# A change to a kernel

A Trainium2 kernel in raw Bass. Each change is traced through the code before it is run; then its result is given, and at the end why.

## The inputs

From the reference program:

~~~python
D_MODEL = 1024
BATCH = 1
SEQ = 512
DEPTH = 2
CONV_CH = D_MODEL // 2
CONV_WIDTH = 31
DIFF_HEADS = 4
DIFF_HEAD_DIM = (D_MODEL // 2) // DIFF_HEADS // 2
DIFF_QK = 2 * DIFF_HEADS * DIFF_HEAD_DIM
DIFF_V = DIFF_HEADS * 2 * DIFF_HEAD_DIM
ROPE_THETA = 500000.0
ROT_DIM = DIFF_HEAD_DIM // 4
GDN_HEADS = 4
GDN_HEAD_DIM = (D_MODEL // 2) // GDN_HEADS
GDN_W = GDN_HEADS * GDN_HEAD_DIM
GDN_CONV = 4
GDN_CHUNK = 64
FOX_HEADS = 4
FOX_HEAD_DIM = (D_MODEL // 2) // FOX_HEADS
FOX_W = FOX_HEADS * FOX_HEAD_DIM
Q_BLOCK = 128
D_FF = ((8 * D_MODEL + 3 * 256 - 1) // (3 * 256)) * 256
EVEN_IN = 2 * CONV_CH + 2 * DIFF_QK + DIFF_V
ODD_IN = 4 * GDN_W + 2 * GDN_HEADS + 3 * FOX_W + FOX_HEADS
MIX_W = CONV_CH + DIFF_V
kernel_name = 'hybrid_conformer_diffattn_gdn_fox'
~~~

The reference program's inputs, by name, type and shape:

~~~text
x: float32 [1, 512, 1024]
mix_norm_w: float32 [2, 1024]
ffn_norm_w: float32 [2, 1024]
final_norm_w: float32 [1024]
w_in_even: float32 [1, 1024, 2560]
conv_w: float32 [1, 31, 512]
conv_b: float32 [1, 512]
conv_ln_w: float32 [1, 512]
conv_ln_b: float32 [1, 512]
lambda_q1: float32 [1, 64]
lambda_k1: float32 [1, 64]
lambda_q2: float32 [1, 64]
lambda_k2: float32 [1, 64]
diff_subln_w: float32 [1, 128]
gdn_conv_w: float32 [1, 4, 1536]
w_in_odd: float32 [1, 1024, 3596]
gdn_a_log: float32 [1, 4]
gdn_dt_bias: float32 [1, 4]
gdn_norm_w: float32 [1, 128]
fox_forget_bias: float32 [1, 4]
w_out: float32 [2, 1024, 1024]
w_gate: float32 [2, 1024, 2816]
w_up: float32 [2, 1024, 2816]
w_down: float32 [2, 2816, 1024]
~~~

## The kernel

This version passes the check below. Parts that the changes do not touch are left out, as marked.

~~~python
import math
import numpy as np
import concourse.bass as bass
from concourse import mybir
P = 128
S = 512
D = 1024
NB = S // P
KD = D // P
FF = 2816
KF = FF // P
H = 4
TAPS, GTAPS = 31, 4
TILE = 1024
BIG = -1.0e30
T_IN0 = 0
T_OUT0 = T_IN0 + 20
T_GU0 = T_OUT0 + KD
T_DN0 = T_GU0 + 2 * KF
T_IN1 = T_DN0 + KF
T_OUT1 = T_IN1 + 29
T_GU1 = T_OUT1 + KD
T_DN1 = T_GU1 + 2 * KF
N_TILES = T_DN1 + KF
# ... lines 25 to 32 left out
HEAD_TILE = 4
RING = 4
RAW = 2
FIRST = 4
WARM = 3
LAST_ADDED = 4
LATE = KF % RING
V_NORM = 0
V_CONVW = 40
V_CONVB = V_CONVW + 4 * TAPS + 4
V_LNW = V_CONVB + 4
V_LNB = V_LNW + 4
V_SUBLN = V_LNB + 4
V_GCONV = V_SUBLN + 1
V_GNORM = V_GCONV + 12 * GTAPS
V_LAM = V_GNORM + 1
V_STACK = V_LAM + 4
V_PICK = V_STACK + 32
V_SPLIT = V_PICK + 16
N_VEC = V_SPLIT + 4
PICK_CUM, PICK_K, PICK_Q, PICK_FORGET = 0, 4, 8, 12
GROUPS, SHIFTS, TAP_STEPS = 4, 4, 8
REPLICATE_AFTER = (13, 19, 23, 24)
UNROLLED = 28
PAD, REP = TAPS - 1, S + 4 * TAP_STEPS - 4
LAG = 6
LEVELS = [1, 2, 4, 8, 16, 32, 64]
def odd_tile(e):
    return T_IN1 + e + (1 if e >= HEAD_TILE else 0)
PE_STEPS, ACT_STEPS, DVE_STEPS, POOL_STEPS = 27, 19, 21, 3
STEP_T0, STEP_Z1, STEP_W, STEP_V, STEP_O, STEP_S, STEP_N, STEP_B = 3, 4, 21, 22, 23, 24, 25, 26
STEP_Z6 = STEP_Z1 + 15
SLOTS = (("g", 0, 0), ("g", 0, 1), ("q", 2), ("q", 3), ("g", 1, 0), ("g", 1, 1), ("q", 4), ("q", 5), ("c", 0), ("g", 2, 0), ("g", 2, 1),
         ("q", 6), ("q", 7), ("g", 3, 0), ("g", 3, 1), ("c", 1), ("c", 2), ("c", 3))
HEAD_SLOTS = (("q", 0), ("q", 1))
QK_TILE_1 = T_IN0 + 5
def slot_tile(n):
    return T_IN0 + 6 + n - sum(s[0] == "c" for s in SLOTS[:n])
def even_order():
    order = []
    order += [("v", 0), ("cw", 0), ("v", 1), ("cw", 1), ("v", 2), ("norm", 0), ("v", 3), ("norm_bc", 0), ("v_evac", 0), ("cw", 2)]
    order += [("qk", (0, part)) for part in range(4)] + [("qk_evac", 0), ("cw", 3)]
    order += [("qk", (1, 0)), ("qk", (1, 1)), ("rope", 0), ("qk", (1, 2)), ("qk", (1, 3)), ("qk_evac", 1)]
    for n, slot in enumerate(SLOTS):
        kind = slot[0]
        last = SLOTS[n - 1] if n else ("q", 1)
        after = [[], [], [], []]
        if last[0] == "q":
            after[0].append(("rope", last[1]))
        if last[0] == "g" and last[2] == 1:
            after[0].append(("gate", last[1]))
        if 3 <= n < 17:
            after[1].append(("diff_t", n - 3))
        if 2 <= n < 17:
            after[1].append(("diff_w", n - 2))
        if last[0] != "c":
            after[1].append(("lo", QK_TILE_1 + RING if not n else slot_tile(n - 1) + RING))
        if 1 <= n < 17:
            after[2].append(("diff_s", n - 1))
            after[3].append(("diff_m", n - 1))
        if n in (6, 10, 14):
            after[2].append(("diff_v", (n - 6) // 4))
        if n == 16:
            after[3] += [("sub_sum", 0), ("sub_ms", 0), ("sub_root", 0), ("sub_rec", 0)]
        if n == 17:
            after[0] += [("diff_t", 14), ("diff_w", 15), ("sub_bc", 0)]
            after[1] += [("sub_mul", 0), ("sub_bc", 1), ("sub_hi", 0)]
            after[2] += [("diff_t", 15), ("sub_mul", 1), ("sub_lo", 0), ("sub_hi", 1), ("sub_bc", 2)]
            after[3] += [("diff_v", 3), ("sub_mul", 2), ("sub_hi", 2), ("sub_lo", 1)]
        for part in range(4):
            if kind == "c":
                order.append(("conv", (slot[1], part)))
            elif kind == "q":
                order.append(("qk", (slot[1], part)))
            else:
                order.append(("val_gate", (n, part)))
            if part < 3 or n < 17:
                order += after[part]
        order.append({"c": ("conv_evac", slot[1]), "q": ("qk_evac", slot[1]), "g": ("gate_evac", n)}[kind])
        if kind == "c" and slot[1]:
            order.append(("ln_add", slot[1]))
        if slot == ("g", 3, 1):
            order.append(("replicate", 2))
        if slot == ("c", 1):
            order.append(("replicate", 3))
    order += after[3]
    order += [("sub_lo", 2), ("ln_sum", 0)] + [("ln_centre", c) for c in range(4)]
    order += [("out_heads", (0, 0, 2)), ("sub_sum", 1), ("out_heads", (0, 2, 3)), ("sub_ms", 1), ("sub_root", 1), ("sub_rec", 1),
              ("ln_sq_add", 1), ("ln_sq_add", 2), ("out_heads", (1, 0, 3)), ("ln_sq_add", 3), ("sub_bc", 3), ("sub_mul", 3), ("sub_hi", 3),
              ("sub_lo", 3), ("ln_var_sum", 0), ("out_heads", (2, 0, 3)), ("ln_var", 0), ("ln_root", 0), ("ln_rec", 0), ("ln_bc", 0),
              ("out_heads", (3, 0, 3))]
    order += [("out_heads", (n, 3, 4)) for n in range(4)]
    for c in range(4):
        order += [("ln_scale", c), ("conv_silu", c)]
        if c:
            order.append(("conv_lo", c - 1))
    return order + [("conv_lo", 3)]
PLAN = ("tktttktatbttattttbtatbtttatabtatbabatabtabtabtatbtabtabtabtatbeeooabeotbeeaoeoebooeeaobeoateebtoaeae"
        "oobaoboabaattbatbabtbatttttaeeoobeotttatebeooattbtteeooabteeooabteoteoeoaeeoaoeebaoeoteaeotbooaeetot"
        "oeoeaoebtoeaeoobaeoeaobtatbeeooaeotbteaeoobeoeaoeeaoeoaeebtoaeeoaoabaoobtttabtbtbtbtbtttbtbtbtbttttb"
        "ttbtppptyppppyyppppyypppyyppy")
def gdn_steps(n):
    return [("gdn", (i, k)) for i in (n, n + 2) for k in range(PE_STEPS) if not (i == NB - 1 and k == STEP_S)]
def odd_streams():
    def fox(n):
        return [(kind, u) for u in range(n, H * NB, 2) for kind in ("fox_s", "fox_m", "fox_p", "fox_t", "fox_w", "fox_v", "fox_y")]
    tiles = []
    for e in range(12, 28):
        tiles += [("tile", (e, part)) for part in range(4)] + [("evac", e)]
        if e >= 24:
            tiles.append(("z_silu", e - 24))
    partial = [("out1", (n, k)) for n in range(RING) for k in range(H)]
    gated = [item for a in range(NB) for item in (("gy", a), ("gy_lo", a))]
    return {"a": gdn_steps(0), "b": gdn_steps(1), "e": fox(0), "o": fox(1), "t": tiles, "k": [("tok", 6), ("tok", 7)], "p": partial, "y": gated}
def odd_order():
    streams = {name: iter(items) for name, items in odd_streams().items()}
    order = [next(streams[name]) for name in PLAN]
    assert all(not list(left) for left in streams.values())
    return order
LAMBDA_INIT = 0.8 - 0.6 * math.exp(-0.3 * 0)
def shape_constants():
# ... lines 154 to 178 left out
def build(nc, x_d, w_d, vec_d, row_d, const_d, rope_d, out_d):
    f32, f32r, i32, bf16 = mybir.dt.float32, mybir.dt.float32r, mybir.dt.int32, mybir.dt.bfloat16
    ALU, ACT, AX = mybir.AluOpType, mybir.ActivationFunctionType, mybir.AxisListType
    DH = 128
    SC_FOX = float(DH) ** -0.5
    SC_DIFF = 0.125
    size = {f32: 4, f32r: 4, bf16: 2}
    def at(name, shape, dt, offset):
        t = nc.alloc_sbuf_tensor_at(name, [P] + list(shape), dt, offset=offset)
        return t, offset + (int(np.prod(shape)) * size[dt] + 31) // 32 * 32
# ... lines 189 to 207 left out
    TOP = 229344
# ... lines 209 to 242 left out
    cacc, q = at("cacc", [4, S], f32, q)
# ... lines 244 to 253 left out
    ub = (ub0, ub1)
# ... lines 255 to 271 left out
    FT, _ = at("FT", [2, NB, P], f32, at_z + 2 * S * 4)
# ... lines 273 to 291 left out
    PS = nc.alloc_psum_tensor("PS", [P, 8, S], f32)
# ... lines 293 to 295 left out
    def over_heads(ap):
        return ap.unsqueeze(1).broadcast_to([P, H, P])
    def per_head(ap):
        return ap.unsqueeze(2).broadcast_to([P, H, P])
    def blk(b):
        return slice(b * P, (b + 1) * P)
    def hd(ps_bank):
        return PS[:, ps_bank].rearrange("p (h c) -> p h c", h=H)
    def fox_out(h, m):
        return AA[:, h, m] if h < H - 1 else last_fox[:, m]
    def vcol(n):
        return vec[:, n:n + 1]
    def conv_bank(c):
        return 2 + SLOTS.index(("c", c)) % 2
    sems = {}
    def sem(name):
        if name not in sems:
            sems[name] = nc.alloc_semaphore(name)
        return sems[name]
    def slot_round(t):
        return t // RING + 1
    def raw_count(t):
        return 16 * (t // RAW + 1 if t < RAW else t // RAW)
    def raw_tile(t):
        return first_raw[:, t - RAW] if RAW <= t < FIRST else raw[:, t % RAW]
    def raw_before(t):
        return t - FIRST if t < FIRST + RAW else t - RAW
    x_loaded = [sem(f"x_loaded{n}") for n in range(5)]
    X_PART = (0, 1, 2, 2, 3, 3, 4, 4)
# ... lines 325 to 338 left out
    UNITS = [(h, i) for h in range(H) for i in range(NB)]
    FINAL = 4
    QK_BANK = [4, 5] + [2 + n % 2 for n, s in enumerate(SLOTS) if s[0] == "q"]
    QK_TILE = [T_IN0 + 4, T_IN0 + 5] + [slot_tile(n) for n, s in enumerate(SLOTS) if s[0] == "q"]
    DIFF_T, DIFF_V = 0, 1
    SUB_BANK, SUB_STAT = (5, 4, 5, 7), (4, 6)
    LN_MEAN, LN_VAR, LN_BC = 4, 5, 4
    SUB_COLS = ((0, 12), (12, 16))
    ROWS_BANK = 7
    TOK_BANK = (4, 5, 4, 5, 4, 5, 6, 7)
# ... lines 349 to 351 left out
    def _(sp):
        def load_x(part):
            n0, n1 = X_PART.index(part), KD - X_PART[::-1].index(part)
            sp.dma_start(xT[:, n0:n1], x_d[:, n0:n1]).then_inc(x_loaded[part], 16)
# ... lines 356 to 368 left out
        def replicate(c):
            sp.wait_ge(sem("gated"), c + 1)
            if c == 1:
                sp.wait_ge(sem("conv_mm"), 1)
            elif c >= 2:
                sp.wait_ge(tile_used, T_OUT0)
            dst = replicas[c]
            for sh in range(SHIFTS):
                for g in range(GROUPS if c < 2 else GROUPS // 2):
                    sp.dma_start(dst[32 * sh:32 * sh + 32, g], ub[c % 2][32 * g:32 * g + 32, sh:sh + REP]).then_inc(sem(f"replicated{c}"), 16)
        for t in range(FIRST, UNROLLED):
            sp.wait_ge(hi_ready[raw_before(t) % RING], slot_round(raw_before(t)))
# ... lines 381 to 387 left out
        with sp.Fori(UNROLLED // RING, N_TILES // RING) as r:
            for j in range(RING):
# ... lines 390 to 393 left out
                src = w_d[bass.ds(r * RING + j, 1)].rearrange("a p c -> (a p) c")
                sp.dma_start(raw[:, j % RAW], src).then_inc(raw_loaded[j % RAW], 16)
        for t in range(N_TILES // RING * RING, N_TILES):
            sp.wait_ge(hi_ready[(t - RAW) % RING], slot_round(t - RAW))
# ... lines 398 to 406 left out
        def lo(t):
            pool.wait_ge(hi_ready[t % RING], slot_round(t))
            if t >= RING:
                pool.wait_ge(tile_used, t - RING + 1)
            nc.gpsimd.tensor_tensor(wring[:, t % RING, 1], raw[:, t % RAW], wring[:, t % RING, 0].bitcast(f32),
                                    ALU.subtract).then_inc(lo_ready[t % RING], 1)
# ... lines 413 to 419 left out
        for kind, a in odd_order():
# ... lines 421 to 434 left out
    def _(act):
        def hi(t):
            if RAW <= t < FIRST:
                act.wait_ge(first_loaded[t - RAW], 16)
            else:
                act.wait_ge(raw_loaded[t % RAW], raw_count(t))
            if t >= RING:
                act.wait_ge(tile_used, t - RING + 1)
            nc.scalar.activation(wring[:, t % RING, 0], raw_tile(t), ACT.Copy).then_inc(hi_ready[t % RING], 1)
        def feed_hi_(s, n):
            nc.scalar.activation(HH[:, n, 0], xT[:, n], ACT.Copy, scale=vcol(V_NORM + KD * s + n)).then_inc(feed_hi, 1)
        def feed_square(s, n):
            if n >= 4 and (s < FINAL or n - 4 <= LAST_ADDED):
                act.wait_ge(ssq_done, 7 * s + max(n - 4, 1))
            elif s:
                act.wait_ge(ssq_done, 7 * s)
            nc.scalar.activation(squares[:, n % 4], xT[:, n], ACT.Square).then_inc(feed_sq, 1)
        def feed(s, n, e0):
            act.wait_ge(evacuated, e0 + n + 1)
            if s < FINAL:
                feed_hi_(s, n)
            feed_square(s, n)
        def norm_root(s):
            act.wait_ge(norm_ms, s + 1)
            nc.scalar.activation(nst[:], nst[:], ACT.Sqrt).then_inc(norm_sqrt, 1)
# ... lines 460 to 501 left out
        def diff_exp(u):
            n = (u % NB + 1) * P
            for m in range(2):
                act.wait_ge(sem("diff_max"), u + 1)
                if u >= 2 and m == 0:
                    act.wait_ge(sem("diff_w"), u - 1)
                nc.scalar.activation(pbuf[:, u % 2, m, 0:n], PS[:, 4 + 2 * (u % 2) + m, 0:n], ACT.Exp,
                                     bias=amax[:, u % 2, m:m + 1],
                                     accum_out=asum[:, u % 2, m:m + 1]).then_inc(sem("diff_exp"), 1)
        def wt_copy(u, sem_t, sem_c, dst, bank, sem_pv):
            h, i = UNITS[u]
            act.wait_ge(sem(sem_t), u + 1)
            if h >= 2 and i == 0:
                act.wait_ge(sem(sem_pv), h - 1)
            nc.scalar.activation(dst[:, h % 2, 0:i + 1, blk(i)],
                                 PS[:, bank, 0:(i + 1) * P].rearrange("p (j c) -> p j c", c=P),
                                 ACT.Copy).then_inc(sem(sem_c), 1)
        for kind, a in even_order():
            if kind == "qk" and a == (0, 0):
                act.wait_ge(sem("masks_loaded"), 16)
                nc.scalar.activation(mask16[:, 0], ident, ACT.Copy).then_inc(sem("mask16"), 1)
                nc.scalar.activation(mask16[:, 1], cmask, ACT.Copy).then_inc(sem("mask16"), 1)
            if kind == "v":
                hi(a + RING)
            elif kind == "norm":
                norm_root(0)
            elif kind == "v_evac":
                act.wait_ge(sem("lam_sum"), 1)
                nc.scalar.activation(lam[:, 4:6], PS[:, 6, 0:2], ACT.Exp).then_inc(sem("lam_exp"), 1)
            elif kind == "qk_evac":
                hi(QK_TILE[a] + RING)
            elif kind == "gate_evac":
                c, m = SLOTS[a][1:]
                hi(slot_tile(a) + RING)
                if m:
                    act.wait_ge(evacuated, slot_tile(a) + 1)
                    nc.scalar.activation(sqb[:, c % 2], sqb[:, c % 2], ACT.Sigmoid).then_inc(sem("gate_sig"), 1)
            elif kind == "conv_evac":
                act.wait_ge(sem("conv_mm"), a + 1)
                nc.scalar.activation(cacc[:, a], PS[:, conv_bank(a)], ACT.Identity, bias=vcol(V_CONVB + a)).then_inc(sem("conv_done"), 1)
            elif kind == "replicate":
                act.wait_ge(sem("gated"), a + 1)
                act.wait_ge(tile_used, T_OUT0)
                for sh in range(SHIFTS):
                    for g in range(GROUPS // 2, GROUPS):
                        nc.scalar.dma_start(replicas[a][32 * sh:32 * sh + 32, g], ub[a % 2][32 * g:32 * g + 32, sh:sh + REP]).then_inc(sem(f"replicated{a}"), 16)
            elif kind == "diff_m":
                diff_exp(a)
            elif kind == "diff_t":
                wt_copy(a, "diff_t", "diff_wt", WT, DIFF_T, "diff_pv")
            elif kind == "diff_v":
                act.wait_ge(sem("diff_pv"), a + 1)
                nc.scalar.activation(oT[:, a], PS[:, DIFF_V], ACT.Copy)
                nc.scalar.activation(osq[:, a], PS[:, DIFF_V], ACT.Square).then_inc(sem("diff_osq"), 1)
            elif kind == "ln_centre":
                act.wait_ge(sem("ln_centred"), a + 1)
                nc.scalar.activation(lnsq[:, a], cacc[:, a], ACT.Square).then_inc(sem("ln_sq"), 1)
            elif kind == "ln_root":
                act.wait_ge(sem("ln_var"), 1)
                nc.scalar.activation(lst[:, 4:8], lst[:, 4:8], ACT.Sqrt).then_inc(sem("ln_root"), 1)
            elif kind == "conv_silu":
                act.wait_ge(sem("ln_scaled"), a + 1)
                nc.scalar.activation(ytmp[:, a], cacc[:, a], ACT.Silu, bias=vcol(V_LNB + a),
                                     scale=vcol(V_LNW + a)).then_inc(sem("y_tmp"), 1)
                act.wait_ge(sem("y_tmp"), a + 1)
                nc.scalar.activation(AA[:, 4 + a, 0], ytmp[:, a], ACT.Copy).then_inc(sem("y_hi"), 1)
# ... lines 568 to 587 left out
        def tok_copy(m):
            act.wait_ge(sem("tok_t"), m + 1)
            nc.scalar.activation((ktok, vtok)[m // 4][:, :, m % 4], PS[:, TOK_BANK[m]].rearrange("p (b c) -> p b c", b=NB),
                                 ACT.Copy).then_inc(sem("tok_ready"), 1)
        for e in range(12):
# ... lines 593 to 600 left out
            act.wait_ge(evacuated, E_IN1 + e + 1)
            nc.scalar.activation(hbuf[:, e % 2], cin[:, 0:S], ACT.Copy, scale=vcol(V_GCONV + GTAPS * e)).then_inc(sem("first_tap"), 1)
            if e == 11:
                tok_copy(5)
# ... lines 605 to 633 left out
        def gdn(i, k):
            st, j = i % 2, i // 2
            X, Y = 4 + 2 * st, 5 + 2 * st
            Zb, Tb, Rb, qe = gbufs[st][0], gbufs[st][1], gbufs[st][2], gbufs[st][5]
            gone = 2 if i == NB - 1 else 0
            def run(pe_step, out, bank, func=ACT.Copy, **kw):
                act.wait_ge(gdn_mm[st], j * PE_STEPS + pe_step + 1)
                nc.scalar.activation(out, bank if type(bank) is not int else hd(bank), func, **kw).then_inc(gdn_act[st], 1)
# ... lines 642 to 668 left out
        def fox_columns(u):
            return (u % NB + 1) * P
        def fox_exp(u):
            n = fox_columns(u)
            act.wait_ge(sem("fox_max"), u + 1)
            nc.scalar.activation(fbuf[:, u % 2, 0:n], PS[:, u % 2, 0:n], ACT.Exp, bias=amax[:, 0, u % 2:u % 2 + 1],
                                 accum_out=asum[:, 0, u % 2:u % 2 + 1]).then_inc(sem("fox_exp"), 1)
        def fox_copy(u):
            n = fox_columns(u)
            act.wait_ge(sem("fox_t"), u + 1)
            nc.scalar.activation(FT[:, u % 2].rearrange("p j c -> p (j c)")[:, 0:n], PS[:, u % 2, 0:n], ACT.Copy).then_inc(sem("fox_wt"), 1)
        def fox_high(u):
            h, i = UNITS[u]
            act.wait_ge(sem("fox_pv"), u + 1)
            nc.scalar.activation(fox_out(h, 0)[:, blk(i)], PS[:, u % 2, 0:P], ACT.Copy).then_inc(sem("fox_hi"), 1)
        for kind, a in odd_order():
# ... lines 685 to 714 left out
    def _(dve):
        V = nc.vector
        seq = [0]
        def link(ins):
            seq[0] += 1
            ins.then_inc(dchain, 1)
            dve.wait_ge(dchain, seq[0])
        def feed_lo(s, n):
            dve.wait_ge(feed_hi, KD * s + n + 1)
            V.scalar_tensor_tensor(HH[:, n, 1], xT[:, n], vcol(V_NORM + KD * s + n), HH[:, n, 0].bitcast(f32),
                                   ALU.mult, ALU.subtract).then_inc(h_ready, 1)
        def add_square(s, n):
            if n == 0:
                return
            dve.wait_ge(feed_sq, KD * s + n + 1)
            if n == 1:
                if s:
                    dve.wait_ge(norm_sum, s)
                V.tensor_tensor(ssq[:], squares[:, 0], squares[:, 1], ALU.add).then_inc(ssq_done, 1)
            else:
                dve.wait_ge(ssq_done, 7 * s + n - 1)
                V.tensor_tensor(ssq[:], ssq[:], squares[:, n % 4], ALU.add).then_inc(ssq_done, 1)
        def norm_rstd_tokens(s, sums):
            dve.wait_ge(norm_sum, s + 1)
            V.tensor_scalar(nst[:], sums, 1.0 / D, 1e-6, ALU.mult, ALU.add).then_inc(norm_ms, 1)
            dve.wait_ge(norm_sqrt, s + 1)
            V.reciprocal(rtok[:], nst[:]).then_inc(norm_tok, 1)
        def norm_copy(s, bank):
            dve.wait_ge(norm_bc, s + 1)
            if s == 0:
                dve.wait_ge(sem("warm_act"), 1)
            V.tensor_copy(rstd[:], PS[:, bank]).then_inc(norm_rstd, 1)
            dve.wait_ge(norm_rstd, s + 1)
        def norm_finish(s, bank):
            norm_rstd_tokens(s, PS[:, bank, 0:NB])
            norm_copy(s, bank)
        def residual(n, e, bank):
            V.tensor_tensor(xT[:, n], xT[:, n], PS[:, bank], ALU.add).then_inc(evacuated, 1)
            dve.wait_ge(evacuated, e + 1)
        def ffn(s, tg, eg, last):
# ... lines 755 to 785 left out
        def lo(t):
            dve.wait_ge(hi_ready[t % RING], slot_round(t))
            V.tensor_tensor(wring[:, t % RING, 1], raw_tile(t), wring[:, t % RING, 0].bitcast(f32),
                            ALU.subtract).then_inc(lo_ready[t % RING], 1)
# ... lines 790 to 804 left out
        def out_proj(s, t0, e0):
            for n in range(KD):
                dve.wait_ge(tile_used, t0 + n + 1)
                residual(n, e0 + n, (e0 + n) % 4)
                if n:
                    feed_lo(s, n - 1)
                    add_square(s, n - 1)
                    lo(t0 + RING + n - 1)
            feed_lo(s, KD - 1)
            add_square(s, KD - 1)
            lo(t0 + RING + KD - 1)
# ... lines 816 to 831 left out
        def rope_finish(j):
            dve.wait_ge(rope_loaded, 16)
            dve.wait_ge(sem("rope_mm"), j + 1)
            dst = qk[:, j // 2 + 4 * (j % 2)]
            V.tensor_tensor(dst, hbuf[:, j % 2], rope[:, 0:S], ALU.mult)
            V.tensor_tensor(sqb[:, j % 2], PS[:, QK_BANK[j]], rope[:, S:2 * S], ALU.mult).then_inc(sem("rope_sin"), 1)
            dve.wait_ge(sem("rope_sin"), j + 1)
            V.tensor_tensor(dst, dst, sqb[:, j % 2], ALU.add).then_inc(sem("qk_ready"), 1)
        def diff_max(u):
            n = (u % NB + 1) * P
            dve.wait_ge(sem("diff_s"), u + 1)
            bank = 4 + 2 * (u % 2)
            V.tensor_reduce(amax[:, u % 2], PS[:, bank:bank + 2, 0:n], AX.X, ALU.max, negate=True).then_inc(sem("diff_max"), 1)
        def diff_combine(u):
            n = (u % NB + 1) * P
            dve.wait_ge(sem("diff_exp"), 2 * u + 2)
            link(V.reciprocal(arec[:, u % 2], asum[:, u % 2]))
            link(V.tensor_scalar(arec[:, u % 2, 1:2], arec[:, u % 2, 1:2], lam[:, 7:8], None, ALU.mult))
            link(V.tensor_scalar(pbuf[:, u % 2, 0, 0:n], pbuf[:, u % 2, 0, 0:n], arec[:, u % 2, 0:1], None, ALU.mult))
            if u >= 2:
                dve.wait_ge(sem("diff_t"), u - 1)
            V.scalar_tensor_tensor(wbuf[:, u % 2, 0:n], pbuf[:, u % 2, 1, 0:n], arec[:, u % 2, 1:2],
                                   pbuf[:, u % 2, 0, 0:n], ALU.mult, ALU.add).then_inc(sem("diff_w"), 1)
        def y_lo(k, chunk, src):
            dve.wait_ge(sem("y_hi"), k)
            V.tensor_tensor(AA[:, chunk, 1], src, AA[:, chunk, 0].bitcast(f32), ALU.subtract).then_inc(y_ready, 1)
        def filter_weights(c):
            some = slice(GROUPS * TAP_STEPS * c, GROUPS * TAP_STEPS * (c + 1))
            n = GROUPS * TAP_STEPS
            w = vec[:, V_CONVW + some.start:V_CONVW + some.stop]
            V.tensor_tensor(cw[:, some], vec[:, V_STACK:V_STACK + 32].unsqueeze(1).broadcast_to([P, n, 32]),
                            w.unsqueeze(2).broadcast_to([P, n, 32]), ALU.mult).then_inc(sem("filter"), 1)
        for kind, a in even_order():
# ... lines 865 to 872 left out
            elif kind == "v_evac":
                dve.wait_ge(sem("lam_exp"), 1)
                link(V.tensor_tensor(lam[:, 6:7], lam[:, 5:6], lam[:, 4:5], ALU.subtract))
                link(V.tensor_scalar(lam[:, 7:8], lam[:, 6:7], -LAMBDA_INIT, None, ALU.add))
                dve.wait_ge(tile_used, 4)
                for b in range(NB):
                    V.tensor_scalar(vtk[:, b], PS[:, b], rtok[:, b:b + 1], None, ALU.mult).then_inc(evacuated, 1)
            elif kind == "qk_evac":
                dve.wait_ge(tile_used, QK_TILE[a] + 1)
                if a >= 2:
                    dve.wait_ge(sem("gated"), {2: 1, 3: 1, 4: 2, 5: 2, 6: 3, 7: 3}[a])
                    dve.wait_ge(sem("qk_ready"), a - 1)
                V.scalar_tensor_tensor(hbuf[:, a % 2], PS[:, QK_BANK[a]], 1.0 if a % 2 else SC_DIFF, rstd[:],
# ... lines 886 to 890 left out
            elif kind == "gate_evac":
                c, m = SLOTS[a][1:]
                dve.wait_ge(tile_used, slot_tile(a) + 1)
                if c:
                    dve.wait_ge(sem("gated"), c)
                dve.wait_ge(sem("qk_ready"), (2, 4, 6, 8)[c])
                V.tensor_tensor((hbuf, sqb)[m][:, c % 2], PS[:, 2 + a % 2], rstd[:], ALU.mult).then_inc(evacuated, 1)
            elif kind == "gate":
                dve.wait_ge(sem("gate_sig"), a + 1)
                if a < 2:
                    dve.wait_ge(sem("pad_zero"), 4)
                else:
                    dve.wait_ge(sem(f"replicated{a - 2}"), 16 * SHIFTS * GROUPS)
                V.tensor_tensor(ub[a % 2][:, PAD:PAD + S], hbuf[:, a % 2], sqb[:, a % 2], ALU.mult).then_inc(sem("gated"), 1)
            elif kind == "rope":
                rope_finish(a)
            elif kind == "diff_m":
                diff_max(a)
            elif kind == "diff_w":
                diff_combine(a)
            elif kind == "ln_add":
                dve.wait_ge(sem("conv_done"), a + 1)
                if a == 1:
                    dve.wait_ge(sem("conv_mm"), 2)
                else:
                    dve.wait_ge(sem("ln_added"), a - 1)
                V.tensor_tensor(ln_total[:], cacc[:, 0] if a == 1 else ln_total[:], cacc[:, a], ALU.add).then_inc(sem("ln_added"), 1)
            elif kind == "ln_sq_add":
                dve.wait_ge(sem("ln_sq"), a + 1)
                if a > 1:
                    dve.wait_ge(sem("ln_sq_added"), a - 1)
                V.tensor_tensor(lnsq[:, 0], lnsq[:, 0], lnsq[:, a], ALU.add).then_inc(sem("ln_sq_added"), 1)
            elif kind == "ln_centre":
                dve.wait_ge(sem("ln_mean_mm"), 1)
                V.scalar_tensor_tensor(cacc[:, a], PS[:, LN_MEAN], -1.0 / 512, cacc[:, a], ALU.mult, ALU.add).then_inc(sem("ln_centred"), 1)
            elif kind == "ln_var":
                dve.wait_ge(sem("ln_var_mm"), 1)
                V.tensor_scalar(lst[:, 4:8], PS[:, LN_VAR, 0:4], 1.0 / 512, 1e-5, ALU.mult, ALU.add).then_inc(sem("ln_var"), 1)
            elif kind == "ln_rec":
                dve.wait_ge(sem("ln_root"), 1)
                V.reciprocal(lst[:, 4:8], lst[:, 4:8]).then_inc(sem("ln_rstd"), 1)
            elif kind == "ln_scale":
                dve.wait_ge(sem("ln_rstd_bc"), 1)
                V.tensor_tensor(cacc[:, a], cacc[:, a], PS[:, LN_BC], ALU.mult).then_inc(sem("ln_scaled"), 1)
            elif kind == "conv_lo":
                y_lo(5 + a, 4 + a, ytmp[:, a])
            elif kind == "sub_ms":
                g = slice(*SUB_COLS[a])
                dve.wait_ge(sem("stat_mm"), a + 1)
                V.tensor_scalar(ost[:, 0, g], PS[:, SUB_STAT[a], g], 1.0 / P, 1e-6, ALU.mult, ALU.add).then_inc(sem("stat_ms"), 1)
                if a == 0:
                    link(V.tensor_scalar(subw[:], vcol(V_SUBLN), 1.0 - LAMBDA_INIT, None, ALU.mult))
            elif kind == "sub_rec":
                g = slice(*SUB_COLS[a])
# ... lines 945 to 958 left out
        def gates_1():
            dve.wait_ge(sem("baf_mm"), 1)
            V.tensor_copy(srow[:], PS[:, 6, 64:76]).then_inc(sem("gate_tmp"), 1)
            V.tensor_copy(baf[:].rearrange("p a b -> p (a b)"), PS[:, 6, 0:48]).then_inc(sem("gate_tmp"), 1)
            dve.wait_ge(sem("gate_tmp"), 2)
            V.tensor_tensor(z8[:, :, 0:4], baf[:, :, 4:8], srow[:, 4:8].unsqueeze(1).broadcast_to([P, NB, 4]), ALU.add)
            link(V.scalar_tensor_tensor(z8[:, :, 4:8], baf[:, :, 8:12], -1.0, srow[:, 8:12].unsqueeze(1).broadcast_to([P, NB, 4]),
                                        ALU.mult, ALU.subtract))
            V.scalar_tensor_tensor(e8[:], z8[:], -1.0, z8[:], ALU.mult, ALU.min).then_inc(sem("gate_args"), 1)
        def gates_2():
            dve.wait_ge(sem("gate_exp"), 3)
            V.tensor_scalar(e8[:], e8[:], 1.0, None, ALU.add).then_inc(sem("gate_one"), 1)
            link(V.tensor_scalar(beta[:], beta[:], 1.0, None, ALU.add))
            link(V.reciprocal(beta[:], beta[:]))
        def gates_3():
            dve.wait_ge(sem("gate_ln"), 1)
            link(V.scalar_tensor_tensor(sp8[:], z8[:], 0.0, e8[:], ALU.max, ALU.add))
            link(V.scalar_tensor_tensor(gtok[:], sp8[:, :, 0:4], -1.0, expa[:].unsqueeze(1).broadcast_to([P, NB, 4]),
                                        ALU.mult, ALU.mult))
            V.tensor_scalar(lftok[:], sp8[:, :, 4:8], -1.0, None, ALU.mult).then_inc(sem("g_ready"), 1)
        def gates_4():
            dve.wait_ge(sem("g_mm"), 1)
            link(V.tensor_copy(scal[:, 0:3].rearrange("p a b c -> p (a b c)"), PS[:, 6, 0:48]))
            V.tensor_tensor(gexp[:, 1], total, cum, ALU.subtract)
            V.tensor_copy(gexp[:, 0], cum)
            V.tensor_copy(gexp[:, 2], total).then_inc(sem("g_sums"), 1)
        def delta_scalars():
            dve.wait_ge(sem("l2_root"), 1)
            link(V.reciprocal(l2s[:], l2s[:]))
            dve.wait_ge(sem("g_exp"), 3)
            V.tensor_scalar(qscal, l2s[:, :, 0:4], SC_FOX, None, ALU.mult)
            link(V.tensor_tensor(kscal[0], l2s[:, :, 4:8], beta[:], ALU.mult))
            V.tensor_tensor(kscal[1], kscal[0], gexp[:, 0], ALU.mult)
            V.tensor_tensor(kscal[2], l2s[:, :, 4:8], gexp[:, 1], ALU.mult).then_inc(sem("gdn_scalars"), 1)
            wanted = scal[:, 1:5].rearrange("p a b c -> p (a b c)")
            link(V.tensor_copy(pairs[:, 0], wanted))
            V.tensor_tensor(pairs[:, 1], wanted, pairs[:, 0].bitcast(f32), ALU.subtract).then_inc(sem("pairs_ready"), 1)
        def spread_rows():
            dve.wait_ge(sem("pairs_t"), 1)
            V.tensor_tensor(rows[:], over_heads(PS[:, ROWS_BANK, 0:P]), per_head(vec[:, V_SPLIT:V_SPLIT + 4]), ALU.mult).then_inc(sem("rows_ready"), 1)
        dve.wait_ge(sem("cin_zero"), 1)
        for e in range(12):
# ... lines 1001 to 1028 left out
            if e == 9:
                gates_4()
                dve.wait_ge(sem("l2_mm"), 8)
                V.tensor_scalar(l2s[:].rearrange("p a b -> p (a b)"), PS[:, 7, 0:32], 1e-6, None, ALU.add).then_inc(sem("l2_ms"), 1)
            if e == 10:
                delta_scalars()
        def gdn(i, k):
            st, j = i % 2, i // 2
            X, Y = 4 + 2 * st, 5 + 2 * st
# ... lines 1038 to 1041 left out
            def product(step):
                dve.wait_ge(gdn_mm[st], j * PE_STEPS + step + 1 - (i == NB - 1 and step > STEP_S))
            if k == 0:
# ... lines 1045 to 1051 left out
                dve.wait_ge(mine, base + 2)
                V.scalar_tensor_tensor(decay, decay, 0.0, over_heads(dmask), ALU.min, ALU.add).then_inc(mine, 1)
            elif k == 1:
                product(1)
# ... lines 1056 to 1075 left out
            elif k == STEP_S:
# ... lines 1077 to 1079 left out
                dve.wait_ge(mine, base + 17)
                V.tensor_tensor(St_b, St_b, hd(Y), ALU.add).then_inc(mine, 1)
            elif k == STEP_N:
                product(k)
                some = slice(4 * i, 4 * i + 4)
                V.tensor_scalar(ost[:, 0, some], PS[:, X, 0:4], 1.0 / P, 1e-6, ALU.mult, ALU.add).then_inc(mine, 1)
                dve.wait_ge(gdn_act[st], j * ACT_STEPS + 19)
                V.reciprocal(ost[:, 1, some], ost[:, 0, some]).then_inc(mine, 1)
            elif k == STEP_B:
                product(k)
                V.scalar_tensor_tensor(qT[:, :, blk(i)], qT[:, :, blk(i)], vcol(V_GNORM), hd(Y), ALU.mult, ALU.mult).then_inc(mine, 1)
        def fox_max(u):
            dve.wait_ge(sem("fox_s"), u + 1)
            V.tensor_reduce(amax[:, 0, u % 2:u % 2 + 1], PS[:, u % 2, 0:(u % NB + 1) * P], AX.X, ALU.max, negate=True).then_inc(sem("fox_max"), 1)
        def fox_scale(u):
            n = (u % NB + 1) * P
            dve.wait_ge(sem("fox_exp"), u + 1)
            link(V.reciprocal(arec[:, 0, u % 2:u % 2 + 1], asum[:, 0, u % 2:u % 2 + 1]))
            V.tensor_scalar(fbuf[:, u % 2, 0:n], fbuf[:, u % 2, 0:n], arec[:, 0, u % 2:u % 2 + 1], None, ALU.mult).then_inc(sem("fox_p"), 1)
        def fox_low(u):
            h, i = UNITS[u]
            dve.wait_ge(sem("fox_hi"), u + 1)
            V.tensor_tensor(fox_out(h, 1)[:, blk(i)], PS[:, u % 2, 0:P], fox_out(h, 0)[:, blk(i)].bitcast(f32), ALU.subtract).then_inc(sem("fox_y"), 1)
        def odd_evac(e):
            dve.wait_ge(tile_used, odd_tile(e) + 1)
            if e == 15:
                for c in range(NB):
                    V.tensor_scalar(vd[:, c], PS[:, c], rtok[:, c:c + 1], None, ALU.mult).then_inc(evacuated, 1)
            elif 16 <= e < 24:
                h, key = (e - 16) // 2, e % 2
                V.scalar_tensor_tensor((kd if key else qd)[:, h], PS[:, 2 + e % 2], 1.0 if key else SC_FOX, rstd[:], ALU.mult, ALU.mult).then_inc(evacuated, 1)
            elif e >= 24:
                dve.wait_ge(sem("fox_pv"), H * NB)
                V.tensor_tensor(zT[:, e - 24], PS[:, 2 + e % 2], rstd[:], ALU.mult).then_inc(evacuated, 1)
# ... lines 1114 to 1127 left out
        for kind, a in odd_order():
# ... lines 1129 to 1143 left out
        for n in range(KD):
            V.scalar_tensor_tensor(outT[:, n], xT[:, n], vcol(V_NORM + KD * FINAL + n), PS[:, 4], ALU.mult, ALU.mult).then_inc(sem("out_ready"), 1)
    @block.tensor
    def _(pe):
        def mm(out, lhsT, rhs, start=True, stop=True):
            return nc.tensor.matmul(out, lhsT, rhs, start=start, stop=stop)
        def product(out, w, x, start, stop):
            mm(out, w[0], x[0], start, False)
            mm(out, w[0], x[1], False, False)
            return mm(out, w[1], x[0], False, stop)
        def wpair(slot, cols):
            return wring[:, slot, 0, cols], wring[:, slot, 1, cols]
        def arrived(t):
            pe.wait_ge(hi_ready[t % RING], slot_round(t))
            pe.wait_ge(lo_ready[t % RING], slot_round(t))
        def stationary(t, e, src, feed=None):
            arrived(t)
            if e >= 4:
                pe.wait_ge(evacuated, e - 3)
            for k in range(KD):
                if feed is not None:
                    pe.wait_ge(h_ready, feed + k + 1)
                last = product(PS[:, e % 4], wpair(t % RING, blk(k)), (src[:, k, 0], src[:, k, 1]), k == 0, k == KD - 1)
            last.then_inc(tile_used, 1)
        def moving(t0, j, e0):
            arrived(t0 + j)
            for m in range(2):
                k = 2 * j + m
                w = wpair((t0 + j) % RING, slice(m * S, (m + 1) * S))
                for b in range(NB):
                    if k == 0:
                        pe.wait_ge(evacuated, e0 + b - 3)
                    last = product(PS[:, (e0 + b) % 4], (HH[:, k, 0, blk(b)], HH[:, k, 1, blk(b)]), w, k == 0, k == KD - 1)
            last.then_inc(tile_used, 1)
        def token_sum(out, src, start=True, stop=True):
            return mm(out, src, ones[:, 0:1], start, stop)
        def spread(out, col):
            return mm(out, col.to_broadcast([P, P]), ident)
        def norm_stats(s, bank):
            pe.wait_ge(ssq_done, 7 * (s + 1))
            for b in range(NB):
                last = token_sum(PS[:, bank, b:b + 1], ssq[:, blk(b)])
            last.then_inc(norm_sum, 1)
        def norm_spread(s, bank):
            pe.wait_ge(norm_tok, s + 1)
            for b in range(NB):
                last = spread(PS[:, bank, blk(b)], rtok[:, b:b + 1])
            last.then_inc(norm_bc, 1)
        def diff_scores(u):
# ... lines 1193 to 1203 left out
            last.then_inc(sem("diff_s"), 1)
        def transpose_w(u, src, bank):
            h, i = UNITS[u]
            for j in range(i + 1):
                last = nc.tensor.transpose(PS[:, bank, blk(j)], src[:, u % 2, blk(j)], ident)
            return last
        def weighted_values(h, wt, v, bank):
            for j in range(NB):
                last = mm(PS[:, bank, j * P:S], v[:, j, blk(h)], wt[:, h % 2, j, j * P:S], j == 0, j == NB - 1)
            return last
        def bank_free(n):
            if n < 2:
                pe.wait_ge(evacuated, 4)
                return
            before = SLOTS[n - 2]
            if before[0] == "g":
                pe.wait_ge(evacuated, slot_tile(n - 2) + 1)
            elif before[0] == "q":
                pe.wait_ge(sem("rope_sin"), before[1] + 1)
            else:
                pe.wait_ge(sem("conv_done"), before[1] + 1)
        def tile_part(t, bank, part):
            for k in (2 * part, 2 * part + 1):
                last = product(PS[:, bank], wpair(t % RING, blk(k)), (HH[:, k, 0], HH[:, k, 1]), k == 0, k == KD - 1)
            if part == 3:
                last.then_inc(tile_used, 1)
# ... lines 1230 to 1232 left out
        for kind, a in even_order():
# ... lines 1234 to 1260 left out
                tile_part(QK_TILE[j], QK_BANK[j], part)
            elif kind == "val_gate":
                n, part = a
                if part == 0:
                    arrived(slot_tile(n))
                    bank_free(n)
                tile_part(slot_tile(n), 2 + n % 2, part)
            elif kind == "conv":
                c, part = a
                if part == 0:
                    bank_free(SLOTS.index(("c", c)))
                    pe.wait_ge(sem("filter"), c + 1)
                    pe.wait_ge(sem(f"replicated{c}"), 16 * SHIFTS * GROUPS)
                src = replicas[c]
                for r in (2 * part, 2 * part + 1):
                    for g in range(GROUPS):
                        last = mm(PS[32 * g:32 * g + 32, conv_bank(c)], cw[:, (GROUPS * c + g) * TAP_STEPS + r], src[:, g, 4 * r:4 * r + S],
                                  r == 0, r == TAP_STEPS - 1)
                if part == 3:
                    last.then_inc(sem("conv_mm"), 1)
            elif kind == "rope":
                pe.wait_ge(rope_loaded, 16)
                pe.wait_ge(evacuated, QK_TILE[a] + 1)
                mm(PS[:, QK_BANK[a]], rope[:, 2 * S:], hbuf[:, a % 2]).then_inc(sem("rope_mm"), 1)
            elif kind == "diff_s":
                if a == 0:
                    pe.wait_ge(sem("mask16"), 2)
                if a % NB == 0:
                    pe.wait_ge(sem("qk_ready"), 2 * (a // NB) + 2)
                diff_scores(a)
            elif kind == "diff_t":
                pe.wait_ge(sem("diff_w"), a + 1)
                if a:
                    pe.wait_ge(sem("diff_wt"), a)
                transpose_w(a, wbuf, DIFF_T).then_inc(sem("diff_t"), 1)
            elif kind == "diff_v":
                pe.wait_ge(sem("diff_wt"), NB * (a + 1))
# ... lines 1298 to 1352 left out
        def ffn(s, tg, eg, norm):
# ... lines 1354 to 1359 left out
            with pe.Fori(1, KF // 2) as r:
                for j in range(RING):
                    t = tg + j
                    slot = t % RING
                    pe.wait_ge(hi_ready[slot], r + slot_round(t))
                    pe.wait_ge(lo_ready[slot], r + slot_round(t))
                    pe.wait_ge(evacuated, r * RING + (eg + j - 3))
                    for k in range(KD):
# ... lines 1368 to 1399 left out
        def tok_transpose(m):
            pe.wait_ge(sem("gsilu"), m + 5)
            if m == 6:
                pe.wait_ge(sem("g_sums"), 1)
            elif m == 7:
                pe.wait_ge(sem("rows_ready"), 1)
            elif m >= 2:
                pe.wait_ge(sem("tok_ready"), m - 1)
            src = kT[:, m] if m < H else sqb[:, m % 2]
            for b in range(NB):
                last = nc.tensor.transpose(PS[:, TOK_BANK[m], blk(b)], src[:, blk(b)], ident)
            last.then_inc(sem("tok_t"), 1)
# ... lines 1412 to 1460 left out
        def picked(out, n, columns=S, start=True, stop=True):
            every = rows[:].rearrange("p a b -> p (a b)")
            return mm(out, pick[:, n:n + 1].to_broadcast([P, P]), every[:, 0:columns], start, stop)
        def heads(out_bank, lhs, rhs):
            for h in range(H):
                last = mm(PS[:, out_bank, blk(h)], lhs(h), rhs(h))
            return last
        def gdn(i, k):
            st, j = i % 2, i // 2
            X, Y = 4 + 2 * st, 5 + 2 * st
# ... lines 1471 to 1474 left out
            def dve_done(n):
                pe.wait_ge(gdn_dve[st], j * DVE_STEPS + n)
            def act_done(n):
                pe.wait_ge(gdn_act[st], j * ACT_STEPS + n)
# ... lines 1479 to 1562 left out
        def fox_scores(u):
            h, i = UNITS[u]
            n = (i + 1) * P
            pe.wait_ge(evacuated, E_IN1 + 18 + 2 * h)
            if u >= 2:
                pe.wait_ge(sem("fox_y"), u - 1)
            mm(PS[:, u % 2, 0:n], qd[:, h, blk(i)], kd[:, h, 0:n], True, False)
            picked(PS[:, u % 2, 0:n], PICK_FORGET + h, n, False, False)
            mm(PS[:, u % 2, blk(i)], mask16[:, 0], mask16[:, 1], False, True).then_inc(sem("fox_s"), 1)
        def fox_values(u):
            h, i = UNITS[u]
            pe.wait_ge(sem("fox_wt"), u + 1)
            for j in range(i + 1):
                last = mm(PS[:, u % 2, 0:P], vd[:, j, blk(h)], FT[:, u % 2, j], j == 0, j == i)
            last.then_inc(sem("fox_pv"), 1)
        for kind, a in odd_order():
# ... lines 1579 to 1607 left out
        def head_out(n, start):
            for h in range(H):
                pe.wait_ge(y_ready, KD + NB)
                last = product(PS[:, n % 4], wpair((T_OUT1 + n) % RING, blk(h)), (y_high[:, h], y_low[:, h]), start and h == 0, h == H - 1)
            last.then_inc(tile_used, 1)
# ... lines 1613 to 1632 left out
def kernel(x, mix_norm_w, ffn_norm_w, final_norm_w, w_in_even, conv_w, conv_b, conv_ln_w, conv_ln_b,
# ... lines 1634 to 1638 left out
    def chunks(w):
        k, n = w.shape
        return w.reshape(k // P, P, n // P, P).transpose(2, 1, 0, 3).reshape(n // P, P, k // P * P)
    def movers(w):
        return w.reshape(4, 2, P, S).transpose(0, 2, 1, 3).reshape(4, P, 2 * S)
    def ffn_tiles(l):
        gu = np.stack([chunks(f(w_gate)[l]), chunks(f(w_up)[l])], axis=1)
        return [gu.reshape(2 * KF, P, TILE), f(w_down)[l].reshape(KF, P, TILE)]
    we, wo = f(w_in_even)[0], f(w_in_odd)[0]
    heads = np.zeros((D, P), np.float32)
    heads[:, 0:8], heads[:, 8:12] = wo[:, 2048:2056], wo[:, 3592:3596]
    heads = chunks(heads)
    val_gate = np.stack([chunks(we[:, 0:512]), chunks(we[:, 512:1024])], axis=1)
    query_key = np.stack([chunks(we[:, 1024:1536]), chunks(we[:, 1536:2048])], axis=1).reshape(8, P, TILE)
    mixed = [query_key[s[1]] if s[0] == "q" else val_gate[s[1], s[2]] for s in HEAD_SLOTS + SLOTS if s[0] != "c"]
    fox_pairs = np.stack([chunks(wo[:, 2056:2568]), chunks(wo[:, 2568:3080])], axis=1).reshape(8, P, TILE)
    stream = np.ascontiguousarray(np.concatenate(
        [movers(we[:, 2048:2560]), np.stack(mixed), chunks(f(w_out)[0])] + ffn_tiles(0)
        + [chunks(wo[:, 0:512]), heads, chunks(wo[:, 512:1536]), movers(wo[:, 3080:3592]), fox_pairs, chunks(wo[:, 1536:2048]),
           chunks(f(w_out)[1])] + ffn_tiles(1)))
    assert stream.shape == (N_TILES, P, TILE)
    def cols(v):
        v = f(v)
        v = v.reshape(v.shape[0] // P, P, -1)
        return v.transpose(1, 0, 2).reshape(P, -1)
    norms = [cols(w) for w in (f(mix_norm_w)[0], f(ffn_norm_w)[0], f(mix_norm_w)[1], f(ffn_norm_w)[1], f(final_norm_w))]
    lams = np.zeros((P, 4), np.float32)
    for n, v in enumerate((lambda_q1, lambda_k1, lambda_q2, lambda_k2)):
        lams[0:64, n] = f(v)[0]
    taps = np.zeros((SHIFTS * TAP_STEPS, 512), np.float32)
    taps[0:TAPS] = f(conv_w)[0]
    taps = taps.reshape(TAP_STEPS, SHIFTS, 4 * GROUPS, 32).transpose(1, 3, 2, 0).reshape(P, 4 * GROUPS * TAP_STEPS)
    kind, block, head = np.arange(P) % 64 // 16, np.arange(P) % 16 // 4, np.arange(P) % 4
    place = np.arange(4)
    pick = [(kind == n)[:, None] * (block[:, None] == place) for n in (0, 2, 3)] + [-1.0 * (kind == 1)[:, None] * (head[:, None] == place)]
    pick = np.concatenate(pick, axis=1).astype(np.float32)
    split = np.where((kind == 1)[:, None], block[:, None] == place, head[:, None] == place).astype(np.float32)
    vecs = np.ascontiguousarray(np.concatenate(
        norms + [taps, cols(f(conv_b)[0]), cols(f(conv_ln_w)[0]), cols(f(conv_ln_b)[0]),
                 cols(f(diff_subln_w)[0]), cols(f(gdn_conv_w)[0].T), cols(f(gdn_norm_w)[0]), lams, np.tile(np.eye(32, dtype=np.float32), (SHIFTS, 1)), pick, split], axis=1))
    assert vecs.shape == (P, N_VEC)
    row = np.concatenate([f(gdn_a_log)[0], f(gdn_dt_bias)[0], f(fox_forget_bias)[0]]).reshape(1, 12)
    xt = np.ascontiguousarray(f(x)[0].T.reshape(KD, P, S).transpose(1, 0, 2))
    const, rope = shape_constants()
    nc = bacc.Bacc("TRN2", target_bir_lowering=False, num_devices=1)
    f32 = mybir.dt.float32
    arrays = {"x_t": xt, "w_stream": stream, "vectors": vecs, "row": row,
              "shape_const": const, "rope_const": rope}
    args = [nc.dram_tensor(n, a.shape, f32, kind="ExternalInput").ap() for n, a in arrays.items()]
    out = nc.dram_tensor("out_t", (P, KD, S), f32, kind="ExternalOutput").ap()
    build(nc, *args, out)
    r = run_bass_kernel_spmd(nc, [arrays], core_ids=[0])
    got = r.results[0]["out_t"]
    return np.ascontiguousarray(got.transpose(2, 1, 0).reshape(1, S, D))
~~~

## The check

Each version is built for the chip and then run in the instruction-level simulator with its race detector on. The run must end, and the outputs must be finite and agree with the reference within bounds. A version can fail by a data race, a semaphore race, a deadlock, NaN or inf, wrong values, a read of memory that it has not written, or a refusal by the build. The simulator fills memory that was never written with NaN and refuses most reads of bytes that still belong to an earlier tile.

## Change 1, to the kernel above

~~~diff
--- before.py
+++ after.py
@@ -51,7 +51,11 @@
 V_SPLIT = V_PICK + 16
 N_VEC = V_SPLIT + 4
 PICK_CUM, PICK_K, PICK_Q, PICK_FORGET = 0, 4, 8, 12
-GROUPS, SHIFTS, TAP_STEPS = 4, 4, 8
+GROUPS, SHIFTS, TAP_STEPS = 4, 4, 6
+FIRST_DIRECT = SHIFTS * TAP_STEPS
+DIRECT = TAPS - FIRST_DIRECT
+V_DIRECT = V_CONVW + 4 * GROUPS * TAP_STEPS
+TAP_SLOTS = ((3, 4, 5, 6, 7, 8, 8), (9, 10, 11, 12, 13, 14, 14), (12, 13, 14, 15, 15, 16, 16), (16, 16, 16, 17, 17, 17, 17))
 REPLICATE_AFTER = (13, 19, 23, 24)
 UNROLLED = 28
 PAD, REP = TAPS - 1, S + 4 * TAP_STEPS - 4
@@ -99,9 +103,13 @@
             after[1] += [("sub_mul", 0), ("sub_bc", 1), ("sub_hi", 0)]
             after[2] += [("diff_t", 15), ("sub_mul", 1), ("sub_lo", 0), ("sub_hi", 1), ("sub_bc", 2)]
             after[3] += [("diff_v", 3), ("sub_mul", 2), ("sub_hi", 2), ("sub_lo", 1)]
+        taps = [("tap", (c, k)) for c in range(4) for k in range(DIRECT) if TAP_SLOTS[c][k] == n]
+        for part in range(4):
+            after[part] += taps[part * len(taps) // 4:(part + 1) * len(taps) // 4]
         for part in range(4):
             if kind == "c":
-                order.append(("conv", (slot[1], part)))
+                if part < TAP_STEPS // 2:
+                    order.append(("conv", (slot[1], part)))
             elif kind == "q":
                 order.append(("qk", (slot[1], part)))
             else:
@@ -536,9 +544,6 @@
                 if m:
                     act.wait_ge(evacuated, slot_tile(a) + 1)
                     nc.scalar.activation(sqb[:, c % 2], sqb[:, c % 2], ACT.Sigmoid).then_inc(sem("gate_sig"), 1)
-            elif kind == "conv_evac":
-                act.wait_ge(sem("conv_mm"), a + 1)
-                nc.scalar.activation(cacc[:, a], PS[:, conv_bank(a)], ACT.Identity, bias=vcol(V_CONVB + a)).then_inc(sem("conv_done"), 1)
             elif kind == "replicate":
                 act.wait_ge(sem("gated"), a + 1)
                 act.wait_ge(tile_used, T_OUT0)
@@ -908,6 +913,20 @@
                 diff_max(a)
             elif kind == "diff_w":
                 diff_combine(a)
+            elif kind == "tap":
+                c, k = a
+                src = ub[c % 2][:, FIRST_DIRECT + k:FIRST_DIRECT + k + S]
+                weight = vcol(V_DIRECT + DIRECT * c + k)
+                if k == 0:
+                    dve.wait_ge(sem("gated"), c + 1)
+                    V.tensor_scalar(cacc[:, c], src, weight, vcol(V_CONVB + c), ALU.mult, ALU.add).then_inc(sem(f"direct{c}"), 1)
+                else:
+                    dve.wait_ge(sem(f"direct{c}"), k)
+                    V.scalar_tensor_tensor(cacc[:, c], src, weight, cacc[:, c], ALU.mult, ALU.add).then_inc(sem(f"direct{c}"), 1)
+            elif kind == "conv_evac":
+                dve.wait_ge(sem("conv_mm"), a + 1)
+                dve.wait_ge(sem(f"direct{a}"), DIRECT)
+                V.tensor_tensor(cacc[:, a], cacc[:, a], PS[:, conv_bank(a)], ALU.add).then_inc(sem("conv_done"), 1)
             elif kind == "ln_add":
                 dve.wait_ge(sem("conv_done"), a + 1)
                 if a == 1:
@@ -1276,7 +1295,7 @@
                     for g in range(GROUPS):
                         last = mm(PS[32 * g:32 * g + 32, conv_bank(c)], cw[:, (GROUPS * c + g) * TAP_STEPS + r], src[:, g, 4 * r:4 * r + S],
                                   r == 0, r == TAP_STEPS - 1)
-                if part == 3:
+                if part == TAP_STEPS // 2 - 1:
                     last.then_inc(sem("conv_mm"), 1)
             elif kind == "rope":
                 pe.wait_ge(rope_loaded, 16)
@@ -1666,7 +1685,9 @@
     for n, v in enumerate((lambda_q1, lambda_k1, lambda_q2, lambda_k2)):
         lams[0:64, n] = f(v)[0]
     taps = np.zeros((SHIFTS * TAP_STEPS, 512), np.float32)
-    taps[0:TAPS] = f(conv_w)[0]
+    taps[:] = f(conv_w)[0][0:FIRST_DIRECT]
+    direct = f(conv_w)[0][FIRST_DIRECT:].T.reshape(4, P, DIRECT).transpose(1, 0, 2).reshape(P, 4 * DIRECT)
+    direct = np.concatenate([direct, np.zeros((P, V_CONVB - V_DIRECT - 4 * DIRECT), np.float32)], axis=1)
     taps = taps.reshape(TAP_STEPS, SHIFTS, 4 * GROUPS, 32).transpose(1, 3, 2, 0).reshape(P, 4 * GROUPS * TAP_STEPS)
     kind, block, head = np.arange(P) % 64 // 16, np.arange(P) % 16 // 4, np.arange(P) % 4
     place = np.arange(4)
@@ -1674,7 +1695,7 @@
     pick = np.concatenate(pick, axis=1).astype(np.float32)
     split = np.where((kind == 1)[:, None], block[:, None] == place, head[:, None] == place).astype(np.float32)
     vecs = np.ascontiguousarray(np.concatenate(
-        norms + [taps, cols(f(conv_b)[0]), cols(f(conv_ln_w)[0]), cols(f(conv_ln_b)[0]),
+        norms + [taps, direct, cols(f(conv_b)[0]), cols(f(conv_ln_w)[0]), cols(f(conv_ln_b)[0]),
                  cols(f(diff_subln_w)[0]), cols(f(gdn_conv_w)[0].T), cols(f(gdn_norm_w)[0]), lams, np.tile(np.eye(32, dtype=np.float32), (SHIFTS, 1)), pick, split], axis=1))
     assert vecs.shape == (P, N_VEC)
     row = np.concatenate([f(gdn_a_log)[0], f(gdn_dt_bias)[0], f(fox_forget_bias)[0]]).reshape(1, 12)
~~~

### Trace

1. The hunks, in order.
 - Constants: `TAP_STEPS` goes from 8 to 6. `FIRST_DIRECT` = 4*6 = 24, `DIRECT` = 31-24 = 7, `V_DIRECT` = 40+96 = 136. `TAP_SLOTS` is new, and `REP` falls from 540 to 532.
 - `even_order`: `("tap", (c, k))` items join the `after` lists, and conv items are emitted for three parts only.
 - Activation queue: the `conv_evac` branch is removed.
 - Vector queue: `tap` and `conv_evac` branches are added, touching `cacc`, `ub`, `vec`, PSUM banks `conv_bank(a)`, and semaphores `direct0` to `direct3` and `conv_done`.
 - Tensor queue: `conv_mm` is incremented at part 2.
 - Host: `taps` keeps rows 0 to 23, and `direct` is packed after it in `vecs`.

2. Host packing. `taps` has 4*6 = 24 rows and receives `conv_w[0:24]`, which matches. It becomes 96 columns at 40 to 135. `direct` is 28 columns plus `V_CONVB - V_DIRECT - 28` = 168-136-28 = 4 zeros, so `V_CONVB` stays at 168 and `N_VEC` is unchanged. Column `V_DIRECT + 7*c + k` holds channel block c, tap 24+k: the reshape (4, P, 7) transposed to (P, 4, 7) gives exactly that. The columns agree.

3. Matmul taps. Conv parts 0, 1, 2 run r = 0,1 / 2,3 / 4,5. Start is at r = 0 and stop at r = 5 = `TAP_STEPS - 1`. `conv_mm` is incremented when `part == 6 // 2 - 1` = 2, the last emitted part. One increment per channel block remains, so waits of `a + 1` are still reachable. The highest moving column is 4*5+512 = 532 = `REP`, so reads fit the replicated width. The `filter_weights` slices use 24 vectors per c: 4*24 = 96, the same 96 columns as the taps. The allocations of `cw`, `replicas` and `ub` are left out, so whether they follow `REP` is not settled here.

4. Operands of the new vector instructions. k = 0 is a `tensor_scalar` with an SBUF source and two `[P, 1]` fp32 scalars from `vec`. The Trainium skill's VectorE page requires two such scalars to share a dtype, and both are fp32. The rest are `scalar_tensor_tensor` with two SBUF tensors over all 128 partitions, both starting at partition 0. The new evacuation adds `cacc` (SBUF) and one PSUM bank, within the limit of one PSUM input. Source columns run from 24 to 24+6+512 = 542 = `PAD + S`, inside what the gate and the padding write, and the first two gates wait `pad_zero` at 4. Legal as printed.

5. Does each tap follow its gate and precede the reuse of `ub[c % 2]`?
 - c = 0: `("gate", 0)` is in slot 2's `after[0]`, since slot 1 is `("g", 0, 1)`. Taps are in slots 3 to 8.
 - The next writer of `ub0` is gate 2 in slot 11. `conv_evac` 0, in slot 8, waits `direct0` at 7 on the same queue, so the reads are finished.
 - c = 1: gate 1 is in slot 6, taps in 9 to 14, and gate 3 overwrites `ub1` in slot 15's `after[0]`, after the last tap in slot 14's `after[3]`. No wait is printed between that read and that write. The VectorE queue is strict FIFO, and the skill's VectorE page says a held-off next operation starts after the pipe empties but warns that this does not protect a read-after-write. This pair is write-after-read, with the read issued earlier. A residual doubt.
 - c = 2: gate 2 in slot 11, taps in 12 to 16. c = 3: gate 3 in slot 15, taps from 16. Each k = 0 waits `gated` at c+1.

6. Earlier first write of `cacc`. Block 0 is now written in slot 3 rather than slot 8, and block 1 in slot 9 rather than 15. Whether anything live shares those bytes depends on the address lines 209 to 271, mostly left out; nothing printed shows an alias, so no finding.

7. Do all seven taps of each block precede that block's `conv_evac` in the vector queue? That evacuation does `dve.wait_ge(sem(f"direct{a}"), DIRECT)`, needing 7, and only the seven taps increment the semaphore, one each, on the same queue.
 - c = 0: slot 8 carries k = 5 and 6. With two items, the slices are part 0 [0:0], part 1 [0:1], part 2 [1:1], part 3 [1:2]. k = 6 is in `after[3]`, and since n = 8 < 17 that list is emitted before `conv_evac` 0. Count is 7.
 - c = 1: finished in slot 14; `conv_evac` 1 is at the end of slot 15. Count is 7.
 - c = 2: slot 15 has k = 3, 4 and slot 16 has k = 5, 6 with three of c = 3. `conv_evac` 2 ends slot 16, n = 16 < 17, so all are emitted first. Count is 7.

8. The last block, c = 3. `TAP_SLOTS[3]` is (16, 16, 16, 17, 17, 17, 17). Slot 16 holds k = 0, 1, 2. Slot 17 holds k = 3, 4, 5, 6: four items, one per part, so `after[3]` gets `("tap", (3, 6))`. The emission is guarded by `if part < 3 or n < 17: order += after[part]`. At n = 17, part 3, both conditions are false, so `after[3]` is skipped. Next in the order comes `("conv_evac", 3)`, then `("ln_add", 3)`. Only after the slot loop does `order += after[3]` place `("tap", (3, 6))`.

9. Consequence on the vector queue. When `conv_evac` 3 is reached, `direct3` has been incremented by k = 0 to 5, so it stands at 6. The wait asks for 7. The missing increment belongs to tap k = 6, which sits later in the same in-order vector stream. No other engine increments `direct3`. The vector engine therefore stops for ever, whatever the other engines do. The old `conv_evac` was on the Activation queue and waited only on `conv_mm`, so the deferred `after[3]` harmed nothing there.

10. Remaining places. Removing the Activation evacuation leaves `conv_done` with one producer, and `bank_free` and `ln_add` both wait on it at `a + 1`, so blocks 0 to 2 proceed. In slot 17, `after[0]` to `after[2]` carry taps 3, 4, 5, each waiting `direct3` at its own k, all reachable.

11. Weighing. The self-wait on `direct3` is certain on every schedule. The unseen allocations and aliases and the write-after-read on `ub1` are only possibilities. The forecast is a hang: the vector queue waiting for `direct3` to reach 7 ahead of the tap that would raise it.

Verdict before the run: it deadlocks (chance of passing: 3 in 100).

### Result

The version deadlocked.

~~~text
DeadlockException: Deadlock detected!
simulate(): machine quiescent with 30 timeline(s) still parked — deadlock:
  core 0 I-2005: parked on SemWait { wait: SyncWait { sync_type: semaphore, id: 221, ant_name: Some("direct3"), wait_mode: sem_ge_imm, wait_value: Some(7), wait_reg: None }, receive_overhead_ns: 7 }
  core 0 I-264: parked on SemWait { wait: SyncWait { sync_type: semaphore, id: 121, ant_name: Some("hi_ready0"), wait_mode: sem_ge_imm, wait_value: Some(7), wait_reg: None }, receive_overhead_ns: 0 }
  core 0 I-342: parked on SemWait { wait: SyncWait { sync_type: semaphore, id: 130, ant_name: Some("evacuated"), wait_mode: sem_ge_imm, wait_value: Some(80), wait_reg: None }, receive_overhead_ns: 35 }
[cut]
~~~

## Trying a fix

Steps 8 and 9 found it: I-2005 is the vector wait for `direct3` at 7, parked at 6 ahead of `("tap", (3, 6))`. The other shown waits, `hi_ready0` and `evacuated`, name no second cause; the rest is cut. Slot 17 must place its taps in parts 0 to 2.

~~~diff
--- before.py
+++ after.py
@@ -105,6 +105,7 @@
             after[3] += [("diff_v", 3), ("sub_mul", 2), ("sub_hi", 2), ("sub_lo", 1)]
         taps = [("tap", (c, k)) for c in range(4) for k in range(DIRECT) if TAP_SLOTS[c][k] == n]
-        for part in range(4):
-            after[part] += taps[part * len(taps) // 4:(part + 1) * len(taps) // 4]
+        parts = 3 if n == 17 else 4
+        for part in range(parts):
+            after[part] += taps[part * len(taps) // parts:(part + 1) * len(taps) // parts]
         for part in range(4):
             if kind == "c":
~~~

With three parts, slot 17's four taps split 1, 1, 2, so k = 6 precedes `conv_evac` 3 and `direct3` reaches 7. Other slots keep their order, and PSUM and SBUF totals stay. Gate 3's overwrite of `ub1` follows `gate_sig`, which follows `gate_evac` 14, issued after the last tap of block 1. The risk left is an alias of `cacc` or `ub` in left-out lines, or a race the stop hid. Chance of passing: 85 in 100.

The patched version passed the check.

The run confirms that putting tap k = 6 ahead of `conv_evac` 3 ends the deadlock. The patch cures the fault: no wait is dropped or added, and no part of the change is lost. "Slot 17 must place its taps in parts 0 to 2" is too strong; the same taps in slot 16 would also precede that evacuation. The run does not cover a chip, where the patched version was not run.

## Why change 1 failed

The deciding rule comes from the code: an in-order stream stops for ever at a wait that counts an increment which it alone makes, and only later. The Trainium skill's PSUM page calls the VectorE queue strict FIFO, so a chip should hang as well (not run).

Before the change the evacuation sat on the Activation queue and waited on `conv_mm` alone, which the Tensor queue raises in part 3 itself, so the deferred list held nothing that it needed.

The trace in hindsight. Steps 8 and 9 decided it.

Step 5 is false twice. "after the last tap in slot 14's `after[3]`": slot 14 has three items, so block 1's k = 6 falls in `after[2]`, and `after[3]` holds tap (2, 2), which reads `ub0`. "No wait is printed between that read and that write": gate 3 waits `gate_sig` at 4. The sigmoid behind it waits `evacuated` at 20, raised by slot 14's `gate_evac`, issued on the Vector queue after that tap. The patched version keeps this order and passed.

Steps 3 and 6 left allocations and aliases open on left-out lines; the patched version leaves both unchanged, and its run raised no complaint.

To carry over. When work is moved to an in-order engine behind a wait on that same engine's own increments, list the generated order for every trip, the last one and its deferred lists included, and check that each such increment that the wait counts precedes the wait.
